# A change to a kernel

A Trainium2 kernel in raw Bass. Each change is traced through the code before it is run; then its result is given, and at the end why.

## The inputs

From the reference program:

~~~python
D_MODEL = 1024
BATCH = 1
SEQ = 256
DEPTH = 2
LRU_WIDTH = D_MODEL // 2
LRU_HEADS = 8
LRU_HEAD_DIM = LRU_WIDTH // LRU_HEADS
CONV_WIDTH = 4
LRU_C = 8.0
RWKV_WIDTH = D_MODEL // 2
RWKV_HEAD_DIM = 64
RWKV_HEADS = RWKV_WIDTH // RWKV_HEAD_DIM
DECAY_LORA = 64
AAA_LORA = 64
GATE_LORA = 128
RWKV_IN = 3 * RWKV_WIDTH + DECAY_LORA + AAA_LORA + GATE_LORA
EVEN_IN = 2 * LRU_WIDTH + RWKV_IN
GN_EPS = 64e-5
DIFF_HEAD_DIM = 64
DIFF_HEADS = D_MODEL // (2 * DIFF_HEAD_DIM)
DIFF_V_DIM = 2 * DIFF_HEAD_DIM
QKV_DIM = 2 * DIFF_HEADS * 2 * DIFF_HEAD_DIM + DIFF_HEADS * DIFF_V_DIM
ROPE_DIM = DIFF_HEAD_DIM // 4
ROPE_THETA = 500000.0
Q_BLOCK = 128
FFN_DIM = 2816
N_EXPERTS = 8
TOP_K = 2
EXPERT_DIM = 3584
RMS_EPS = 1e-6
F32 = jnp.float32
HEAD_DIM = 64
H_MLA = 8
H_MOBA = 8
MLA_WIDTH = H_MLA * HEAD_DIM
MOBA_WIDTH = H_MOBA * HEAD_DIM
D_MIX = MLA_WIDTH + MOBA_WIDTH
Q_LORA = 256
KV_LORA = 128
NOPE_DIM = 64
ROPE_DIM_2 = 32
V_DIM = HEAD_DIM
QK_DIM = NOPE_DIM + ROPE_DIM_2
def setup_inputs(seed=0):
    out = dict(first_inputs(seed))
    for name, value in second_inputs(seed + 1).items():
        if name != "x":
            out[name + "_2"] = value
    return out
def setup_inputs(seed=0):
    import zlib
    import numpy as np
    out = dict(_drawn_inputs(seed))
    spreads = {}
    factors = {'e_gate_a_b': 8.0,
     'e_gate_x_b': 8.0,
     'e_k_k': 5.003,
     'e_k_a': 2.867,
     'e_gn_w': 3.784,
     'e_gn_b': 3.861,
     'o_k_norm': 3.204,
     'o_lambda_q1': 2.719,
     'o_subln': 4.035,
     'norm_g_2': 8.0,
     'b_ada_2': 8.0,
     'mla_q_norm_g_2': 8.0,
     'mla_w_uq_2': 2.847,
     'mla_kv_norm_g_2': 8.0,
     'mla_q_g_2': 8.0,
     'mla_k_g_2': 8.0,
     'moba_q_g_2': 8.0,
     'moba_k_g_2': 8.0,
     'rel_bias_2': 4.944}
    for name, (base, spread) in spreads.items():
        noise = np.random.default_rng([zlib.crc32(name.encode()), seed]).standard_normal(out[name].shape)
        drawn = base * np.exp(spread * noise) if base else spread * noise
        out[name] = __import__('jax').numpy.asarray(drawn.astype(out[name].dtype))
    for name, factor in factors.items():
        out[name] = (out[name] * factor).astype(out[name].dtype)
    return out
~~~

## The kernel

This version passes the check below. Parts that the changes do not touch are left out, as marked.

~~~python
import math
from contextlib import ExitStack
import numpy as np
import concourse.bass as bass
from concourse import mybir
F32 = mybir.dt.float32
F32R = mybir.dt.float32r
I32 = mybir.dt.int32
U32 = mybir.dt.uint32
ALU = mybir.AluOpType
ACT = mybir.ActivationFunctionType
AX = mybir.AxisListType.X
P = 128
T = 256
TT = T // P
D = 1024
KD = D // P
BANK = 512
# ... lines 19 to 25 left out
NE = 8
# ... lines 27 to 29 left out
ITEMS = NE + 3
# ... lines 31 to 128 left out
def make_plan():
    plan = Plan()
    add = plan.add
    def norm(tag, half=None, by="vvvv"):
        for u in range(4) if half is None else (2 * half, 2 * half + 1):
# ... lines 134 to 232 left out
    def chunk(c, m):
        add(("qkv", c, m), "av"[m], {0: 4, 3: 4, 4: 6, 5: 6}.get(c, 0) + m)
# ... lines 235 to 278 left out
    for l in range(DEPTH2):
        for u in range(4):
            add((("h", l), "xT", u), "v", 4 + u)
        def z_chunk(c):
            for m in range(TT):
                add(("z", l, c, m), {1: "vv", 5: "aa"}.get(c, "av")[m],
# ... lines 285 to 326 left out
class Halves:
# ... lines 328 to 335 left out
        self.before = []
# ... lines 337 to 351 left out
    def add(self, name, dims, src, fill):
# ... lines 353 to 357 left out
        self.row(name, dims, src, pair[1], pair, ("fill", fill) if fill is not None else ("half", self.firsts))
# ... lines 359 to 362 left out
def make_halves(I):
# ... lines 364 to 366 left out
    for c in W_IN_ORDER:
        n = min(BANK, EVEN_IN - c * BANK)
        halves.over_k(("w_in", c), I["e_w_in"][0], c * BANK, n, ("w_in", (c * BANK + n) // 256 - 1))
    halves.place([head] + base)
    for j in range(2):
        for c in range(2):
            src = I["e_w_out"][0][j * W:(j + 1) * W, c * BANK:(c + 1) * BANK].rearrange("(k p) n -> p k n", p=P)
            halves.add(("w_out", c, j), [KD // 2, BANK], src, ("w_out", c, TT - 1) if j else None)
    halves.place(FFN_PAIRS + base + [head])
    for c in range(len(FFN_CHUNKS) + 1):
        if c < len(FFN_CHUNKS):
            for kind, src in (("G", "e_ffn_gate"), ("Up", "e_ffn_up")):
                halves.over_k((kind, c), I[src][0], FFN_CHUNKS[c][0], FFN_CHUNKS[c][1], (kind, c, TT - 1))
        for n in range(2 if c else 0):
            at, pw = FFN_CHUNKS[c - 1]
            src = I["e_ffn_down"][0][at:at + pw, n * BANK:(n + 1) * BANK]
# ... lines 383 to 386 left out
    for c in QKV_ORDER:
        halves.over_k(("qkv", c), I["o_w_qkv"][0], c * BANK, BANK, ("qkv", c, TT - 1))
    for j in range(2):
        for c in range(2):
            src = I["o_w_o"][0][j * W:(j + 1) * W, c * BANK:(c + 1) * BANK].rearrange("(k p) n -> p k n", p=P)
# ... lines 392 to 394 left out
    for l in range(DEPTH2):
        halves.place(([head, b0, z0, b1, z1, head, b0, z0, b1, z1, head, b0, b1],
                      [z0, z1, b0, b1, head, z0, z1, b0, b1, head, z0, b0, b1])[l])
        for c in Z_ORDER:
            c0, n = (0, HEAD0) if c == 0 else (HEAD0 + (c - 1) * BANK, BANK)
            if c == 4:
                pair = halves.next_pair()
                halves.row(("up_q", l), [2, 768], I["mla_w_uq_2"][l].rearrange("(k p) n -> p k n", p=P),
                           pair[1], pair[1:], ("fill", ("up", l, 1, TT - 1)))
                halves.row(("up_kv", l), [1, 1024], I["mla_w_ukv_2"][l].rearrange("(k p) n -> p k n", p=P),
                           pair[0], pair[:1], ("fill", ("up", l, 3, TT - 1)))
            halves.over_k(("z", l, c), I["w_in_2"][l], c0, n, ("z", l, c, TT - 1))
        halves.place([head] + base)
        for j in (1, 0):
            for c in range(2):
                src = I["w_out_2"][l][j * W:(j + 1) * W, c * BANK:(c + 1) * BANK].rearrange("(k p) n -> p k n", p=P)
                halves.add(("wo2", l, c, j), [KD // 2, BANK], src, None if j else ("w_out", l, c, TT - 1))
    return halves
PARAM_ROWS = [("e_ln_mix", 8), ("e_ln_ffn", 8), ("o_ln_mix", 8), ("o_ln_ffn", 8), ("e_conv_w", 16),
# ... lines 414 to 425 left out
NROWS = [sum(n for _, n in r) for r in (PARAM_ROWS, PARAM_ROWS_2)]
NPARAM = P + NROWS[1]
# ... lines 428 to 441 left out
class Chain:
    def __init__(self, eng, own):
        self.eng, self.own, self.made = eng, own, {}
    def __call__(self, instruction, to=None):
        sem = self.own if to is None else to
        self.made[sem.num] = self.made.get(sem.num, 0) + 1
        instruction.then_inc(sem, 1)
        self.eng.wait_ge(sem, self.made[sem.num])
    def twice(self, instruction, sem):
        self.made[sem.num] = self.made.get(sem.num, 0) + 2
        instruction.then_inc(sem, 2)
        self.eng.wait_ge(sem, self.made[sem.num])
    def once_more(self, sem):
        self.made[sem.num] += 1
        self.eng.sem_inc(sem, 1)
def build(nc, I, consts, buckets, out):
    halves = make_halves(I)
    scratch = nc.dram_tensor("bias_rows", (NE, P * BIAS_ROW), F32, kind="Internal").ap()
    ctx = ExitStack()
    with ctx:
        def sb(name, shape, dt=F32):
            return ctx.enter_context(nc.sbuf_tensor(name, shape, dt))
        def sem(name):
            return ctx.enter_context(nc.semaphore(name))
# ... lines 466 to 469 left out
        CST = sb("CST", [P, NCONST])
        aligned(8192)
        X = sb("X", [P, TT, D])
# ... lines 473 to 475 left out
        XT = sb("XT", [P, KD, T])
        YT = sb("YT", [P, KD, T])
        BIAS = sb("BIAS", [P, NE, T])
        big_base = nc.sbuf_base
        assert xn_base % 8192 == 0 and xt_base % 8192 == 0 and big_base % 8192 == 0
        BIG = sb("BIG", [P, 12288 + 25930])
        PRM = sb("PRM", [P, NPARAM])
        GAINS = sb("GAINS", [P, 1024])
        ROUTER = sb("ROUTER", [P, KD, NE])
        POS = sb("POS", [P, 2 * TT], I32)
        SM = sb("SM", [P, 768])
        IX = sb("IX", [P, TT, 8], U32)
        ITEM = sb("ITEM", [1, 16], I32)
        bank = ctx.enter_context(nc.psum_tensor("bank", [P, 8 * BANK], F32))
        banks = [bank[:, i * BANK:(i + 1) * BANK] for i in range(8)]
        def R(at, n):
            assert at + n <= 25930
            return BIG[:, 12288 + at:12288 + at + n]
        def cst(name):
            at, n = WHERE[name]
            return CST[:, at:at + n]
        def prm(name, i=0):
            at = PARAM_AT[name] + i
            return PRM[:, at:at + 1]
        small_at = [0]
        def small(n):
            small_at[0] += n
            assert small_at[0] <= 768
            return SM[:, small_at[0] - n:small_at[0]]
        IDENT = cst("ident")
        filled = sem("bank_filled")
        emptied = {"a": sem("bank_emptied_by_scalar"), "v": sem("bank_emptied_by_vector"),
                   "e": sem("scores_read_by_scalar")}
        raw_loaded = [sem(f"weight_load{i}_landed") for i in range(LOADS)]
        high_ready = sem("weight_half_high_ready")
        low_ready = sem("weight_half_low_ready")
        first_half_used = sem("first_weight_half_used")
        x_high = sem("x_high_ready")
        y_low = sem("mixer_result_low_ready")
        ada_loaded = [sem(f"ada_slot{i}_loaded") for i in range(ADA_SLOTS)]
        ada_used = sem("ada_slot_used")
# ... lines 517 to 523 stand in the diff
        lru_w_cleared = sem("lru_gate_weights_cleared")
        lru_w_loaded = sem("lru_gate_weights_loaded")
        small_loaded = sem("small_inputs_loaded")
        bias_saved = sem("bias_rows_saved")
        bias_loaded = sem("bias_loaded")
        bias_ready = sem("bias_rows_ready")
        moe_gain_loaded = sem("moe_gain_loaded")
        squares = sem("squares_ready")
# ... lines 532 to 538 stand in the diff
        qk_built = sem("mla_keys_built")
        diff_squares = sem("diff_squares_ready")
        diff_sums = sem("diff_sums_ready")
        diff_roots = sem("diff_inverse_norms_ready")
        diff_ready = sem("diff_queries_and_keys_ready")
        o_scaled = sem("o_of_half_the_heads_ready")
        mla_ready = sem("mla_queries_and_keys_ready")
        g_done = sem("gpsimd_done")
        lam_abs = sem("lambda_abs_ready")
        lam_exp = sem("lambda_exp_ready")
        gates_ready = sem("lru_gates_ready")
        decay_arg = sem("lru_decay_arg_ready")
        decay_ready = sem("lru_decay_ready")
        root_arg = sem("lru_root_arg_ready")
        root_ready = sem("lru_root_ready")
        shifted = sem("shifted_ready")
        lora_in = sem("lora_inputs_ready")
        lora_out = sem("lora_gates_ready")
        cum_ready = sem("cumulated_decay_ready")
        exps_ready = sem("decay_exps_ready")
        key_squares = sem("key_squares_ready")
        key_roots = sem("key_inverse_norms_ready")
        shift_scaled = sem("unshifted_part_ready")
        chunk_ops = sem("chunk_operands_ready")
        inverse_in = sem("inverse_operands_ready")
        values_summed = sem("next_state_terms_of_values_summed")
        gn_ready = sem("group_norm_ready")
        bonus_shifted = sem("bonus_with_norm_shift_ready")
        gn_var = sem("group_variance_ready")
        gn_root = sem("group_root_ready")
        yT_ready = sem("mixer_result_ready")
        angles = sem("angles_ready")
        sines = sem("sines_ready")
        lam_dots = sem("lambda_dots_ready")
        lam_exps = sem("lambda_exps_ready")
        qk_sums = sem("qk_sums_ready")
        qk_squares = sem("qk_squares_ready")
        qk_roots = sem("qk_roots_ready")
        qk_ready = sem("qk_ready")
        maxima = sem("score_maxima_ready")
        exps = sem("score_exps_ready")
# ... lines 580 to 596 left out
        m_loaded = [sem(f"expert_slot{i}_loaded") for i in range(E_SLOTS)]
# ... lines 598 to 607 left out
        out_saved = sem("out_saved")
# ... lines 609 to 791 left out
        gate_d = I["o_moe_gate"].rearrange("l e (k p) f -> p (l e) k f", p=P)
        up_d = I["o_moe_up"].rearrange("l e (k p) f -> p (l e) k f", p=P)
        down_d = I["o_moe_down"].rearrange("l e (k p) d -> p (l e) k d", p=P)
# ... lines 795 to 810 left out
        for c in range(EC + 1):
# ... lines 812 to 814 left out
            if c == 0:
                for n in range(2):
                    for m in range(TT):
                        E_PLAN.add(("Y", m, n), "v")
# ... lines 819 to 846 left out
        def e_wait_taken(eng, it, name):
            i = E_PLAN.index[name]
            eng.wait_ge(m_emptied[E_PLAN.by[i]], e_count(it, E_PLAN.by[i], i))
# ... lines 850 to 857 left out
        def e_load(sp, expert, q):
            kind, c, j = E_TILES[q]
            at = sum(E_CHUNKS[:c])
            k = 2 if kind == "Dn" else 2048 // E_CHUNKS[c]
            if kind == "Dn":
                src = down_d[:, bass.ds(expert, 1), at // P + 2 * j:at // P + 2 * j + 2, :]
            else:
                w = gate_d if kind == "G" else up_d
                src = w[:, bass.ds(expert, 1), k * j:k * j + k, at:at + E_CHUNKS[c]]
            dst = half(q % E_SLOTS).rearrange("p (l k n) -> p l k n", l=1, k=k)
            sp.dma_start(dst, src).then_inc(m_loaded[q % E_SLOTS], 16)
        def e_loads(sp, it, expert, first):
            for q in range(first, N_SPLIT):
                if q >= E_SLOTS:
                    e_tile_used(sp, it + 1, q - E_SLOTS)
                else:
                    e_tile_used(sp, it, q - E_SLOTS + N_SPLIT)
                e_load(sp, expert, q)
        def expert_loads(sp):
            wait_used(sp, halves.index["qkv", QKV_ORDER[5], 1])
            for q in range(2):
                e_load(sp, 0, q)
            for c in range(2):
                wait_used(sp, halves.index["w_o", c, 0])
                for q in (2 * c + 2, 2 * c + 3):
                    e_load(sp, 0, q)
            e_load(sp, 0, 6)
            e_loads(sp, 0, 0, E_SLOTS)
            sp.wait_ge(items_ready, 1)
            sp.wait_ge(items_all, 1)
            n = sp.value_load(ITEM[0:1, 12:13], min_val=NE, max_val=ITEMS)
            with sp.Fori(1, n) as it:
                e_loads(sp, it, sp.value_load(ITEM[0:1, bass.ds(it, 1)], min_val=0, max_val=NE - 1), 0)
            return n
        def half(i):
            return BIG[:, i * HALF_TILE:(i + 1) * HALF_TILE]
        def e_tile(eng, it, name):
            q = E_TILES.index(name)
            eng.wait_ge(m_loaded[q % E_SLOTS], it * (16 * TURNS) + 16 * (q // E_SLOTS + 1))
            return half(q % E_SLOTS)
        def bc(a, axis, shape):
# ... lines 899 to 905 stand in the diff
                    sp.wait_ge(yT_ready, 1)
                elif name == ("qkv", QKV_ORDER[2], 0):
                    sp.wait_ge(filled, PLAN.filled(("hT", len(FFN_CHUNKS) - 1, 1)))
                elif name == ("qkv", QKV_ORDER[2], 1):
                    sp.wait_ge(filled, PLAN.filled(("Dn", len(FFN_CHUNKS) - 1, 1, 1)))
                elif name == ("z", 0, 0, 0):
                    n_items = expert_loads(sp)
                    e_tile_used(sp, n_items, N_SPLIT - E_SLOTS + 1)
                elif name == ("z", 0, 0, 1):
                    e_tile_used(sp, n_items, N_SPLIT - E_SLOTS + 3)
                elif name == ("z", 0, 2, 1):
                    e_tile_used(sp, n_items, N_SPLIT - E_SLOTS + 5)
                elif name == ("z", 1, 0, 0):
                    sp.wait_ge(filled, PLAN.filled(("pair", 0, "scores", 7, 1)))
                if i >= LOADS:
                    wait_landed(sp, i - LOADS)
                if halves.before[i] is not None:
                    wait_used(sp, halves.before[i])
                dst = BIG[:, at:at + dims[0] * dims[1]].rearrange("p (k n) -> p k n", k=dims[0])
# ... lines 925 to 933 stand in the diff
            for half, n in enumerate(NROWS):
                pool.dma_start(ROWS[0:n, half * P:half * P + P], I[f"rows{half}"]).then_inc(rows_loaded, 16)
            def inverse_root(n):
                pool.wait_ge(mean_square, n + 1)
                g.tensor_tensor(out=s_rs[n], in0=s_ms[n], in1=s_half[:, 0:2], op=ALU.pow).then_inc(inverse_rms, 1)
            def diff_root(hf, q):
                n = 2 * hf + q
                pool.wait_ge(diff_sums, n + 1)
                a = s_qk[:, 16 * n:16 * n + 16]
                g.tensor_tensor(out=a, in0=a, in1=s_half, op=ALU.pow).then_inc(diff_roots, 1)
            def o_root(hf):
                pool.wait_ge(o_sums, hf + 1)
                a = v3(s_mean, TT)[:, :, 4 * hf:4 * hf + 4]
                g.tensor_tensor(out=a, in0=a, in1=v3(s_half[:, 0:8], TT), op=ALU.pow).then_inc(o_roots, 1)
            g.memset(s_half, -0.5).then_inc(rows_cleared, 1)
            pool.wait_ge(rows_cleared, 1)
            inverse_root(0)
            loads = [(POS[:, 0:2 * TT], I["pos"].rearrange("s m p -> p (s m)")),
                     (GAINS[:, :], I["gains"].partition_broadcast(P)), (WLA, I["lora"]), (WG2, I["e_g2"][0]),
                     (s_relb[0:32, :], I["rel_bias_2"]), (BUCK[0:32, :], buckets),
                     (ROUTER[:, :, :], I["o_router"][0].rearrange("(k p) e -> p k e", p=P))]
            for dst, src in loads:
                pool.dma_start(dst, src, allow_slow_non_contiguous=True).then_inc(small_loaded, 16)
            assert len(loads) == N_SMALL
            g.memset(R(24112, 1024), 0.0).then_inc(lru_w_cleared, 1)
            g.memset(LX[:, :, 0:CONV - 1], 0.0).then_inc(rows_cleared, 1)
            g.memset(EPP[:, :, :, 0:1], 1.0).then_inc(rows_cleared, 1)
            pool.wait_ge(lru_w_cleared, 1)
            for dst, name in ((GAW, "e_gate_a_w"), (GXW, "e_gate_x_w")):
                src = I[name][0].rearrange("(c h) i j -> h i c j", h=2)
                for h in range(2):
                    pool.dma_start(dst[64 * h:64 * h + 64, :, 64 * h:64 * h + 64], src[h])\
                        .then_inc(lru_w_loaded, 16)
            wait_taken(pool, "bias")
            rows = scratch.rearrange("h (q i) -> h q i", q=P)
            pool.dma_start(rows, ROWB[0:NE, :].unsqueeze(1).broadcast_to([NE, P, BIAS_ROW])).then_inc(bias_saved, 16)
            pool.wait_ge(bias_saved, 16)
            pool.wait_ge(lru_done, 1)
            pool.dma_start(BIAS[:, :, :], bass.AP(scratch.tensor, 127, [[BIAS_ROW - 1, P], [P * BIAS_ROW, NE], [1, T]]))\
                .then_inc(bias_loaded, 16)
            inverse_root(1)
            def modulation_weights(first, end):
                for q in range(first, end):
# ... lines 977 to 979 left out
                    for h in range(2):
                        l, n0 = divmod(i * ADA_W + h * 1024, 3 * D)
                        src = I["w_ada_2"][l][k * P:(k + 1) * P, n0:n0 + 1024]
# ... lines 983 to 987 left out
            for hf in range(2):
                diff_root(hf, 0)
                diff_root(hf, 1)
            pool.wait_ge(diff_ready, 2)
            pool.dma_start(GMOE, I["o_ln_ffn"][0].partition_broadcast(P)).then_inc(moe_gain_loaded, 16)
# ... lines 993 to 998 left out
        def _(pe):
            mm = nc.tensor.matmul
            def x_columns(tag, n):
                for u in (2 * n, 2 * n + 1):
                    b = fill(pe, (tag, "xT", u))
                    for k in range(2):
                        for m in range(TT):
                            d = 2 * u + k
                            last = nc.tensor.transpose(b[:, (2 * k + m) * P:(2 * k + m + 1) * P],
                                                       X[:, m, d * P:(d + 1) * P], IDENT)
                    last.then_inc(filled, 1)
            def x_scaled(n, tag):
                pe.wait_ge(rms_diag, n)
                for u in range(4):
                    b = fill(pe, (tag, "xT", u))
                    for k in range(2):
                        for m in range(TT):
                            d = 2 * u + k
                            last = mm(b[:, (2 * k + m) * P:(2 * k + m + 1) * P],
                                      X[:, m, d * P:(d + 1) * P], DIAG[:, m, :], start=True, stop=True)
# ... lines 1019 to 1075 left out
            pe.wait_ge(ident_loaded, 16)
            pe.wait_ge(rows_loaded, 16 * 2)
            b = fill(pe, "params")
            for half, n in enumerate(NROWS):
                last = nc.tensor.transpose(b[:, half * P:half * P + n], ROWS[0:n, half * P:half * P + P],
# ... lines 1081 to 1438 left out
            def heads_to_channels(hf):
                pe.wait_ge(diff_ready, hf + 1)
                for u in range(4 * hf, 4 * hf + 4):
                    b = fill(pe, ("qkT", u))
                    for j in range(2):
                        at = u % 4 // 2 * D + (4 * hf + u % 2 * 2 + j) * P
# ... lines 1445 to 1448 left out
                for u in (4 * hf + 2, 4 * hf + 3):
# ... lines 1450 to 1555 left out
            def scattered(it):
                for n in range(2):
                    for m in range(TT):
                        b = e_fill(pe, it, ("Y", m, n))
# ... lines 1560 to 1565 left out
            def item(it, first=False):
# ... lines 1567 to 1588 left out
                def expert_down(c, tiles):
                    e_wait_taken(pe, it, ("hT", c, halves_of(c) - 1))
# ... lines 1591 to 1601 left out
                def expert_hidden(c):
                    for h in range(halves_of(c)):
                        b = e_fill(pe, it, ("hT", c, h))
                        e_wait_taken(pe, it, ("Up", c, h))
# ... lines 1606 to 1634 left out
            n_items = pe.value_load(ITEM[0:1, 12:13], min_val=NE, max_val=ITEMS)
            with pe.Fori(1, n_items) as it:
                item(it)
            pe.wait_ge(m_emptied["v"], n_items * E_BY["v"] + E_BY["v"])
            pe.sem_inc(m_filled, 2)
            scattered(n_items)
            pe.wait_ge(x_ready, 1)
# ... lines 1642 to 1759 left out
        def _(v):
# ... lines 1761 to 1766 left out
                v.wait_ge(squares, n + 1)
                V(stt(s_ms[n], s_ss[n][:, 0, :], 1e-6, s_ss[n][:, 1, :], ADD, ADD), mean_square)
            def diagonal(n):
                mean_squares(n)
                v.wait_ge(inverse_rms, n + 1)
                V(ts(DIAG[:, 0, :], IDENT, s_rs[n][:, 0:1], None, MUL))
                V(ts(DIAG[:, 1, :], IDENT, s_rs[n][:, 1:2], None, MUL), rms_diag)
            lows, x_lows = [0], [0]
            def low(n=1):
                for g in range(lows[0], min(lows[0] + n, len(halves.split))):
                    whole = raw(v, halves.split[g])
                    n_ = whole.shape[1]
                    v.wait_ge(high_ready, g + 1)
                    high_at, low_at = halves.pairs[g]
                    V(tt_(WM[low_at][:, 0:n_], whole, WM[high_at][:, 0:n_].bitcast(F32), SUB), low_ready)
                    lows[0] = g + 1
            def gemm(tiles, evacuate, splits):
                for c in range(tiles):
                    if 2 * c < splits:
                        low()
                    evacuate(c)
                    if 2 * c + 1 < splits:
                        low()
            def x_out(tag, gain=None, shift=None, units=range(4)):
                for u in units:
                    b = take(v, tag + (u,))
                    x_lows[0] += 1
                    v.wait_ge(x_high, x_lows[0])
                    if gain is None:
                        d2 = slice(2 * u, 2 * u + 2)
                        V(tt_(XTL[:, d2, :], b.rearrange("p (g t) -> p g t", g=2), XTH[:, d2, :].bitcast(F32), SUB), ev)
                        continue
                    for k in range(2):
                        i = 2 * u + k
                        src = b[:, k * T:(k + 1) * T]
                        to = ev if k else None
                        if shift is None:
                            V(stt(XTL[:, i, :], src, gain(i), XTH[:, i, :].bitcast(F32), MUL, SUB), to)
                        else:
                            V(ts(XT[:, i, :], src, gain(i), shift(i), MUL, ADD))
                            V(tt_(XTL[:, i, :], XT[:, i, :], XTH[:, i, :].bitcast(F32), SUB), to)
# ... lines 1808 to 1820 stand in the diff
            V(ts(s_l[0], lam_, -1.0, None, MUL))
            V(tt_(s_l[1], s_l[0], lam_, ALU.max), lam_abs)
            V(ts(s_subg, prm("o_subln"), 1.0 - LAMBDA_INIT, None, MUL))
            low()
            x_out(("mix0", "xT"), lambda i: prm("e_ln_mix", i), units=(0, 1))
            low()
            x_out(("mix0", "xT"), lambda i: prm("e_ln_mix", i), units=(2, 3))
            low()
            def softplus():
                v.wait_ge(lam_exp, 1)
                V(ts(s_l[3], s_l[2], 2.0, None, ADD))
                V(d.reciprocal(s_l[3], s_l[3]))
                V(tt_(s_l[3], s_l[2], s_l[3], MUL))
                V(tt_(s_l[4], s_l[3], s_l[3], MUL))
                V(ts(s_l[5], s_l[4], 1.0 / 19, None, MUL))
                for k in (17, 15, 13, 11, 9, 7, 5, 3):
                    V(stt(s_l[5], s_l[5], 1.0 / k, s_l[4], ADD, MUL))
                V(stt(s_l[5], s_l[5], 1.0, s_l[3], ADD, MUL))
                V(ts(s_l[0], s_l[0], 0.0, 8.0, ALU.max, MUL))
                V(stt(s_l[5], s_l[5], 16.0, s_l[0], MUL, ADD))
            def rotations():
                v.wait_ge(small_loaded, 16 * N_SMALL)
                v.wait_ge(const_loaded, 16)
                V(d.tensor_copy(s_posf, POS[:, :]))
                for i, (at, w, f) in enumerate(((0, 8, "freq1"), (8, 8, "freq1"), (16, 16, "freq2"), (32, 16, "freq2"))):
                    V(ts(s_ang[:, at:at + w], cst(f), s_posf[:, i:i + 1], None, MUL))
                r, rc, k_ = s_ang[:, 0:48], s_ang[:, 48:96], s_turn
                V(ts(k_, r, 1.0 / TWO_PI, None, MUL))
                V(ts(k_, k_, 12582912.0, None, ADD))
                V(ts(k_, k_, 12582912.0, None, SUB))
                c1, c2 = 6.28125, 0.0019350051879882812
                for c in (c1, c2, TWO_PI - c1 - c2):
                    V(stt(r, k_, -c, r, MUL, ADD))
                V(ts(rc, r, math.pi / 2, None, ADD))
                V(ts(k_, rc, math.pi, -TWO_PI, ALU.is_gt, MUL))
                V(tt_(rc, rc, k_, ADD))
                V(ts(s_ang, s_ang, 3.1415925, -3.1415925, ALU.min, ALU.max), angles)
            def lambdas():
                lams = G_LAM.rearrange("p (a b w) -> p a b w", a=2, b=2)
                prod = YT[:, 7, 0:128].rearrange("p (a w) -> p a w", a=2)
                V(tt_(prod, lams[:, :, 0, :], lams[:, :, 1, :], MUL))
# ... lines 1862 to 2102 left out
            def down(c, n):
                for m in range(TT):
                    x = X[:, m, n * BANK:(n + 1) * BANK]
# ... lines 2106 to 2138 left out
            x1 = X[:, 0, BANK:]
            V(tt_(x1, x1, take(v, ("Dn", last_c, 1, 0)), ADD), ev)
            x_out(("mix1", "xT"), lambda i: prm("o_ln_mix", i), units=(0, 1))
            x1 = X[:, 1, BANK:]
# ... lines 2143 to 2168 left out
            def sums(hf, q):
                v.wait_ge(diff_squares, 2 * hf + q + 1)
                a = s_qk[:, 32 * hf + 16 * q:32 * hf + 16 * q + 16]
# ... lines 2172 to 2176 left out
            def turned(hf, q):
                x = QKVB[:, :, q * D + hf * BANK:q * D + (hf + 1) * BANK].rearrange("p m (g w) -> p m g w", w=64)
# ... lines 2179 to 2184 left out
            def scaled(hf):
                v.wait_ge(diff_roots, 2 * hf + 2)
                keys = QKVB[:, :, D + hf * BANK:D + (hf + 1) * BANK].rearrange("p m (g w) -> p m g w", w=64)
                roots = v3(s_qk[:, 32 * hf + 16:32 * hf + 32], TT)
                V(tt_(keys, keys, bc(roots, 3, [P, TT, 8, 64]), MUL))
            def heads_out(hf):
                for u in (4 * hf + 1, 4 * hf + 3):
                    b = take(v, ("qkT", u)).rearrange("p (g t) -> p g t", g=2)
                    V(ts(QKT[hf][:, 2 * (u % 4):2 * (u % 4) + 2, :], b, prm("qk_columns", u % 4 // 2), None, MUL), ev)
# ... lines 2194 to 2218 left out
            def o_sums_of(hf):
                v.wait_ge(o_squares, 4 * hf + 4)
                a = v3(s_mean, TT)[:, :, 4 * hf:4 * hf + 4]
                s0 = s_sum0[:, :, 4 * hf:4 * hf + 4]
                V(stt(s_eps, s0, 1e-6, s0, MUL, MUL))
                V(stt(a, a, 1.0 / P, s_eps, MUL, ADD), o_sums)
            def o_norm(hf):
                v.wait_ge(o_roots, hf + 1)
                a = v3(s_mean, TT)[:, :, 4 * hf:4 * hf + 4]
                o = OA[:, :, hf * BANK:(hf + 1) * BANK].rearrange("p m (g w) -> p m g w", w=P)
# ... lines 2229 to 2295 left out
            for m in range(TT):
                V(tt_(XN[:, m, :], X[:, m, :], GMOE, MUL), moe_gained)
# ... lines 2298 to 2300 left out
            def lows_of(it):
                split = [0]
                def low_through(q):
                    for q in range(split[0], min(q + 1, N_SPLIT)):
                        v.wait_ge(w_high, it * N_SPLIT + (q + 1))
                        tt_(E_WL[q % E_SLOTS], half(q % E_SLOTS), E_WH[q % E_SLOTS].bitcast(F32), SUB).then_inc(w_low, 1)
# ... lines 2307 to 2367 left out
            def result_added(it):
                for n in range(2):
                    for m in range(TT):
                        comb = comb_before[:, m, bass.ds(it, 1)]
                        x = X[:, m, n * BANK:(n + 1) * BANK]
                        stt(x, e_take(v, it, ("Y", m, n)), comb, x, MUL, ADD).then_inc(me, 1)
# ... lines 2374 to 2376 left out
            def item(it, low_through, first=False):
# ... lines 2378 to 2386 left out
                for c in range(EC):
# ... lines 2388 to 2400 left out
                    for h in range(halves_of(c)):
                        b = e_take(v, it, ("Up", c, h))
                        e_wait_taken(v, it, ("G", c, h))
# ... lines 2404 to 2409 left out
            n_items = v.value_load(ITEM[0:1, 12:13], min_val=NE, max_val=ITEMS)
            with v.Fori(1, n_items) as it:
                item(it, lows_of(it))
            low()
            result_low(n_items)
            result_added(n_items)
            V(d.memset(s_junk, 0.0), v_ended)
            v.sem_inc(x_ready, 1)
            low()
            for l in range(DEPTH2):
                V(stt(s_gs, s_mod[:, 24 * l + 8:24 * l + 16], 1.0, prms("norm_g_2", 8, 8 * l), ADD, MUL), mod_ready)
                diagonal(4 + l)
# ... lines 2422 to 2529 left out
                        V(d.tensor_copy(GATE[1][:, n * BANK:(n + 1) * BANK], take(v, ("mod_gate", 1, n))), ev)
                z_out(2)
                low()
                rope_tables()
                low()
                z_out(3)
                moba_sums()
                mla_out()
                moba_scaled()
                mla_keys()
                low()
                low()
                z_out(4)
                low()
                mla_scaled()
                low()
                for u in range(1, 8, 2):
                    b = take(v, ("mlaT", l, u)).rearrange("p (g t) -> p g t", g=2)
                    V(ts(QKT2[0:96, 2 * u:2 * u + 2, :], b[0:96], prm("mla_columns", 2 * l + u // 4)[0:96], None, MUL), ev)
                masked(0)
                masked(1)
                for m in range(TT):
                    V(d.tensor_copy(ZB[:, m, ZG:ZG + BANK], take(v, ("z", l, 1, m))), ev)
                for u in range(UNITS + 1):
                    if u < UNITS - 2:
                        masked(u + 2)
                    if u:
                        values_out(u - 1)
                    if u in (1, 2):
                        low()
                    elif u == 4:
                        wait_taken(v, ("z", l, 5, 1))
                        heads_gated(512, ZGB)
                    elif u == 6:
                        x_out(("yT", l), units=(2, 3))
                v.wait_ge(mla_gate, l + 1)
                heads_gated(0, ZG)
                x_out(("yT", l), units=(0, 1))
                def gated_sum(c):
                    for m in range(TT):
# ... lines 2570 to 2576 stand in the diff
                gated_sum(1)
                low()
        @block.scalar
        def _(act):
# ... lines 2581 to 2588 stand in the diff
                for u in units:
                    b = take(act, tag + (u,))
                    if gain is None:
                        A(f(XTH[:, 2 * u:2 * u + 2, :], b.rearrange("p (g t) -> p g t", g=2), ACT.Copy), x_high)
                        continue
                    for k in range(2):
                        i = 2 * u + k
                        A(f(XTH[:, i, :], b[:, k * T:(k + 1) * T], ACT.Copy if shift is None else ACT.Identity,
                            bias=0.0 if shift is None else shift(i), scale=gain(i)), x_high if k else None)
            highs = [0]
            def high(n=1):
                for g in range(highs[0], min(highs[0] + n, len(halves.split))):
                    whole = raw(act, halves.split[g])
                    A(f(WM[halves.pairs[g][0]][:, 0:whole.shape[1]], whole, ACT.Copy), high_ready)
                    highs[0] = g + 1
            def gemm(tiles, evacuate, splits):
                for c in range(tiles):
                    if 2 * c < splits:
                        high()
                    evacuate(c)
                    if 2 * c + 1 < splits:
                        high()
# ... lines 2611 to 2620 stand in the diff
            high()
            act.wait_ge(rows_cleared, 3)
            def unshifted(c):
                for u in w_in_units(c):
                    b = take(act, ("w_in", u))
                    for i in range(2):
                        k = 2 * u - 8 + i
                        A(f(PS[:, k, :], b[:, i * T:(i + 1) * T], ACT.Copy, scale=s_omm[:, k:k + 1]),
                          shift_scaled if i else None)
            def sigmoids(name, to, biases):
                for u in range(4):
                    b = take(act, (name, u))
                    for j in range(2):
                        c = 2 * (u % 2) + j
                        A(f(to[u // 2][:, c, :], b[:, j * T:(j + 1) * T], ACT.Sigmoid, bias=prm(biases[u // 2], c)),
                          ea if j else None)
            def token_rows(u):
                A(f((TMK, TMT, TMV)[u // 2][:, u % 2, :], take(act, ("by_token", u)), ACT.Copy), ea)
            high()
            act.wait_ge(lam_abs, 1)
            A(f(s_l[2], s_l[1], ACT.Exp, scale=-1.0), lam_exp)
            for u in range(2):
                b = take(act, ("w_in", u)).rearrange("p (c t) -> p c t", c=2)
                A(f(LX[:, 2 * u:2 * u + 2, CONV - 1:CONV - 1 + T], b, ACT.Copy), ea)
            high()
            unshifted(5)
            high()
            act.wait_ge(shifted, 1)
            A(f(TWX[0:64, :], PS[0:64, 12, :], ACT.Tanh), lora_in)
            A(f(SXG, PS[:, 13, :], ACT.Sigmoid), lora_in)
            sigmoids("lora", (TMP, KB), ("e_w0", "e_a0"))
            high()
            for c in range(4):
                A(f(KT[:, c, :], KB[:, c, :], ACT.Identity, scale=prm("e_k_a", c), bias=s_omka[:, c:c + 1]))
            high()
            act.wait_ge(cum_ready, 1)
            per_chunk = CW.rearrange("p c (k t) -> p c k t", t=HALF)
            A(f(EP, per_chunk, ACT.Exp, scale=-math.exp(-0.5)), exps_ready)
            A(f(EN, CW, ACT.Exp, scale=math.exp(-0.5)), exps_ready)
            unshifted(3)
            high()
# ... lines 2662 to 2678 left out
            A(f(s_cc, PRM[:, PARAM_AT["c_2"]:PARAM_AT["c_2"] + KD], ACT.Silu), c_silu)
# ... lines 2680 to 2732 left out
            x_squares(1, 0)
            high()
            wait_taken(act, ("w_out", 1, 1))
            x_squares(1, 1)
# ... lines 2737 to 2763 left out
            x_squares(2, 0)
            high()
            wait_taken(act, ("Dn", last_c, 1, 1))
            x_squares(2, 1)
# ... lines 2768 to 2781 left out
            def head_squares(hf, q):
                c = 2 * q + hf
                wait_taken(act, ("qkv", c, 1))
                A(f(SQ[:, q], QKVB[:, :, c * BANK:(c + 1) * BANK], ACT.Square), diff_squares)
            def heads_out(hf):
                for u in (4 * hf, 4 * hf + 2):
                    b = take(act, ("qkT", u)).rearrange("p (g t) -> p g t", g=2)
                    A(f(QKT[hf][:, 2 * (u % 4):2 * (u % 4) + 2, :], b, ACT.Copy, scale=prm("qk_columns", u % 4 // 2)), ea)
# ... lines 2790 to 2857 left out
            def highs_of(it):
                split = [0]
                def high_through(q):
                    for q in range(split[0], min(q + 1, N_SPLIT)):
                        act.wait_ge(m_loaded[q % E_SLOTS], it * (16 * TURNS) + 16 * (q // E_SLOTS + 1))
                        f(E_WH[q % E_SLOTS], half(q % E_SLOTS), ACT.Copy).then_inc(w_high, 1)
# ... lines 2864 to 2868 left out
            x_squares(3, 0)
            first_highs(0)
            wait_taken(act, ("w_o", 1, 1))
            x_squares(3, 1)
# ... lines 2873 to 2886 left out
                    b = take_bank(u).rearrange("p (k s) -> p k s", k=4)
                    f(XGH[:, 4 * u:4 * u + 4, :], b, ACT.Copy).then_inc(xg_high, 1)
            def result_high(it):
                act.wait_ge(down_done, it * N_DOWN + N_DOWN)
                for n in range(2):
                    f(YEH[:, n, :], banks[E_BANKS + n][:, :], ACT.Copy).then_inc(ye_high, 1)
            x_bank = [banks[E_PLAN.index[("XG", u)] % E_BANKS][:, :] for u in range(2)]
            act.wait_ge(m_filled, E_N)
            x_high_part(lambda u: x_bank[u])
            def item(it, high_through, first=False):
                def hidden_high(c):
                    for h in range(halves_of(c)):
                        b = e_take(act, it, ("hT", c, h)).rearrange("p (k s) -> p k s", k=4)
                        f(E_HTH[:, h], b, ACT.Copy).then_inc(xh_high, 1)
                high_through(2)
                if not first:
                    result_high(it)
                for c in range(EC):
                    if c:
                        high_through(e_at("G", c) + 2)
                        hidden_high(c - 1)
                    high_through(e_at("G", c) + 3)
                    for h in range(halves_of(c)):
                        b = e_take(act, it, ("G", c, h))
                        if c:
                            e_wait_taken(act, it, ("Up", c - 1, h))
                        f(E_SIL[:, h, :], b, ACT.Silu).then_inc(me, 1)
                    if c == 0:
                        high_through(e_at("G", 0) + 4)
                        b = e_take(act, it, "PT")[:, 0:T].rearrange("p (m t) -> p m t", m=TT)
                        f(E_PT, b, ACT.Copy).then_inc(me, 1)
                high_through(e_at("Up", EC - 1) + 3)
                x_high_part(lambda u: e_take(act, it, ("XG", u)))
                high_through(e_at("Dn", EC - 2, 1) + 3)
                hidden_high(EC - 1)
                high_through(N_SPLIT)
            item(0, first_highs, first=True)
            act.wait_ge(items_ready, 1)
            n_items = act.value_load(ITEM[0:1, 12:13], min_val=NE, max_val=ITEMS)
            with act.Fori(1, n_items) as it:
                item(it, highs_of(it))
# ... lines 2928 to 2943 stand in the diff
                def z_out(c):
                    c0, n = (0, HEAD0) if c == 0 else (HEAD0 + (c - 1) * BANK, BANK)
                    if c == 4:
                        A(f(MOBA_V[0][:, :, 1:65], v3(take(act, ("z", l, c, 0)), 8), ACT.Copy), ea)
                        return
                    for m in range(TT if c == 5 else 1):
                        A(f(ZB[:, m, c0:c0 + n], take(act, ("z", l, c, m))[:, 0:n],
                            ACT.Silu if c == 5 else ACT.Copy), ea)
                def moba_squares(q):
                    wait_taken(act, ("z", l, 2 + q, 1))
                    A(f(MSQ[q], ZB[:, :, ZQ + 512 * q:ZQ + 512 * q + 512], ACT.Square), qk_squares if q else None)
                def exponentials(u):
                    g = u % 4
                    act.wait_ge(maxima, UNITS * (l + 1) + u + 1)
                    if u >= 2:
                        act.wait_ge(filled, PLAN.filled(("pair", l, "weightsT", u - 2, 1)))
                    for c in range(2):
                        for m in range(TT):
                            at, w = 2 * (u % 2) * BANK + c * BANK + m * P, (m + 1) * P
                            q = 16 * m + 2 * g + c
                            A(f(EE2[:, u % 2, c, m * P:m * P + w], bank[:, at:at + w], ACT.Exp,
                                bias=s_nm3[:, u % 2, c, m:m + 1], scale=s_qk[:, q:q + 1] if u >= 4 else 1.0),
                              exps if (c, m) == (1, 1) else None)
                    act.sem_inc(emptied["e"], 2)
                def weights_out(u):
                    for c in range(2):
                        b = take(act, ("pair", l, "weightsT", u, c))[:, 0:3 * P].rearrange("p (k q) -> p k q", k=3)
                        if u >= 2 and c == 0:
                            act.wait_ge(filled, PLAN.filled(("pair", l, "values", u - 2)))
                        A(f(PT2[:, u % 2, c], b, ACT.Copy), ea)
                high()
                z_out(0)
                high()
                wait_taken(act, ("z", l, 0, 1))
                for i, (c0, n, m) in enumerate(((0, 256, 0), (0, 256, 1), (ZC, 128, 0), (ZC, 128, 1))):
                    A(f(SCR2[:, 0:n], ZB[:, m, c0:c0 + n], ACT.Square, accum_out=s_qk[:, i:i + 1]),
                      qk_squares if i == 3 else None)
                root(3 * l + 1, qk_sums, qk_roots, s_qk[:, 0:4])
                high()
                z_out(2)
# ... lines 2984 to 3059 left out
~~~

## The check

Each version is built for the chip and then run in the instruction-level simulator with its race detector on. The run must end, and the outputs must be finite and agree with the reference within bounds. A version can fail by a data race, a semaphore race, a deadlock, NaN or inf, wrong values, a read of memory that it has not written, or a refusal by the build. The simulator fills memory that was never written with NaN and refuses most reads of bytes that still belong to an earlier tile.

## Change 1, to the kernel above

~~~diff
--- before.py
+++ after.py
@@ -517,7 +517,7 @@
         ident_loaded = sem("ident_loaded")
         v_done = sem("vector_done")
         a_done = sem("scalar_done")
-        x_loaded = sem("x_loaded")
+        x_loaded = [sem(f"x_part{i}_loaded") for i in range(2 * TT)]
         const_loaded = sem("consts_loaded")
         rows_loaded = sem("param_rows_loaded")
         rows_cleared = sem("rows_cleared")
@@ -532,7 +532,8 @@
         mean_square = sem("mean_square_ready")
         inverse_rms = sem("inverse_rms_ready")
         rms_diag = sem("inverse_rms_diagonal_ready")
-        x_half = sem("x_half_ready")
+        x_part = sem("x_part_of_hybrid_layer_ready")
+        params_copied = sem("parameter_columns_copied")
         x_ready = sem("x_ready")
         conv_ready = sem("conv_ready")
         lru_done = sem("lru_done")
@@ -899,7 +900,10 @@
             return a.unsqueeze(axis).broadcast_to(shape)
         @block.sync
         def _(sp):
-            sp.dma_start(X[:, :, :], I["x"][0].rearrange("(m p) d -> p m d", p=P)).then_inc(x_loaded, 16)
+            for c in range(2):
+                for m in range(TT):
+                    sp.dma_start(X[:, m, c * BANK:(c + 1) * BANK], I["x"][0][m * P:(m + 1) * P, c * BANK:(c + 1) * BANK])\
+                        .then_inc(x_loaded[TT * c + m], 16)
             sp.dma_start(CST[:, 0:P], consts[:, 0:P]).then_inc(ident_loaded, 16)
             for i, (name, dims, src, at) in enumerate(halves.rows):
                 if name == ("G", 0, 0):
@@ -925,9 +929,12 @@
                 sp.dma_start(dst, src).then_inc(raw_loaded[i % LOADS], 16)
                 if i == 1:
                     sp.dma_start(CST[:, P:], consts[:, P:]).then_inc(const_loaded, 16)
-            sp.wait_ge(x_ready, 3)
-            sp.dma_start(out[0].rearrange("(m p) d -> p m d", p=P), X[:, :, :]).then_inc(out_saved, 16)
-            sp.wait_ge(out_saved, 16)
+            for c in range(2):
+                for m in range(TT):
+                    sp.wait_ge(x_part, 2 * TT + TT * c + m + 1)
+                    sp.dma_start(out[0][m * P:(m + 1) * P, c * BANK:(c + 1) * BANK], X[:, m, c * BANK:(c + 1) * BANK])\
+                        .then_inc(out_saved, 16)
+            sp.wait_ge(out_saved, 16 * 2 * TT)
         @block.gpsimd
         def _(pool):
             g = nc.gpsimd
@@ -1808,13 +1815,15 @@
             def add_row(name, c, m):
                 x = X[:, m, c * BANK:(c + 1) * BANK]
                 V(tt_(x, x, take(v, name + (c, m)), ADD), ev)
+            v.wait_ge(ident_loaded, 16)
+            diagonal(0)
             b = take(v, "params")
-            V(d.tensor_copy(PRM[:, 0:NROWS[0]], b[:, 0:NROWS[0]]))
+            V(d.tensor_copy(PRM[:, 0:NROWS[0]], b[:, 0:NROWS[0]]), params_copied)
             V(d.tensor_copy(PRM[:, P:P + NROWS[1]], b[:, P:P + NROWS[1]]), ev)
+            V.once_more(params_copied)
             PAR = PRM[:, :]
             def prms(name, n, i=0):
                 return PAR[:, PARAM_AT[name] + i:PARAM_AT[name] + i + n]
-            diagonal(0)
             lam_ = prms("e_lru_lambda", 4)
             V(ts(s_omka, prms("e_k_a", 4), -1.0, 1.0, MUL, ADD))
             V(ts(s_omm, prms("e_shift_mu", CT_RW), -1.0, 1.0, MUL, ADD))
@@ -2570,7 +2579,7 @@
                         tmp = SCR2
                         V(tt_(tmp, GATE[l][:, c * BANK:(c + 1) * BANK], take(v, ("w_out", l, c, m)), MUL), ev)
                         x = X[:, m, c * BANK:(c + 1) * BANK]
-                        V(tt_(x, x, tmp, ADD), {(0, 1): x_half, (1, 1): x_ready}.get((c, m)))
+                        V(tt_(x, x, tmp, ADD), x_part)
                 low(2)
                 gated_sum(0)
                 low()
@@ -2581,8 +2590,9 @@
             A = Chain(act, a_done)
             f = nc.scalar.activation
             ea = emptied["a"]
-            def x_squares(n, half):
+            def x_squares(n, half, added=lambda m: None):
                 for m in range(TT):
+                    added(m)
                     A(f(JUNK, X[:, m, half * BANK:(half + 1) * BANK], ACT.Square, scale=1.0 / 32,
                         accum_out=s_ss[n][:, half, m:m + 1]), squares if (half, m) == (1, 1) else None)
             def x_out(tag, gain=None, shift=None, units=range(4)):
@@ -2611,10 +2621,10 @@
             def root(n, ready, to, a):
                 act.wait_ge(ready, n)
                 A(f(a, a, ACT.Sqrt), to)
-            act.wait_ge(x_loaded, 16)
-            x_squares(0, 0)
-            x_squares(0, 1)
+            for hf in range(2):
+                x_squares(0, hf, lambda m, n=hf: act.wait_ge(x_loaded[TT * n + m], 16))
             high()
+            act.wait_ge(params_copied, 2)
             x_out(("mix0", "xT"), lambda i: prm("e_ln_mix", i), units=(0, 1))
             high()
             x_out(("mix0", "xT"), lambda i: prm("e_ln_mix", i), units=(2, 3))
@@ -2928,16 +2938,12 @@
             high()
             result_high(n_items)
             high()
-            e_wait_taken(act, n_items, ("Y", 1, 0))
-            x_squares(4, 0)
-            e_wait_taken(act, n_items, ("Y", 1, 1))
-            x_squares(4, 1)
+            for hf in range(2):
+                x_squares(4, hf, lambda m, n=hf: e_wait_taken(act, n_items, ("Y", m, n)))
             for l in range(DEPTH2):
                 if l:
-                    act.wait_ge(x_half, 1)
-                    x_squares(5, 0)
-                    act.wait_ge(x_ready, 2)
-                    x_squares(5, 1)
+                    for hf in range(2):
+                        x_squares(5, hf, lambda m, n=hf: act.wait_ge(x_part, TT * n + m + 1))
                 act.wait_ge(mod_ready, l + 1)
                 x_out((("h", l), "xT"), lambda i: s_gs[:, i:i + 1], lambda i: s_mod[:, 24 * l + i:24 * l + i + 1])
                 high()
~~~

### Trace

1. Hunks in order.
 - `x_loaded`: one semaphore becomes a list of 2·TT = 4.
 - `x_half` is replaced by `x_part`, and `params_copied` is new.
 - SP input: one DMA of X becomes four of [128, 512].
 - SP output: one DMA becomes four, gated by `x_part`, with a final wait of 64 on `out_saved`.
 - Vector start: `ident_loaded` wait added, `diagonal(0)` moved ahead of the copies into PRM, and `params_copied` raised twice.
 - `gated_sum`: every add increments `x_part`.
 - `x_squares` gains a callback `added(m)`.
 - Scalar start: four `x_loaded` waits, plus `params_copied` 2 before `x_out`.
 - Scalar norms 4 and 5: finer waits on ("Y", m, n) and on `x_part`.

2. Input DMAs. The index is `TT * c + m`: (c,m) = (0,0)→0, (0,1)→1, (1,0)→2, (1,1)→3. Destination `X[:, m, c*512:(c+1)*512]` is [128, 512], and the source rows m·128.. by columns c·512.. have the same shape. Together they cover 256×1024 with no overlap. Each DMA owns its semaphore and is waited at 16. The Trainium skill's page on DMA warns that DMAs in flight on one semaphore can fill each other's count, and that only the full 16 means the data landed. Separate semaphores meet that warning.

3. Scalar side of the input. The loop hf=0,1 and m=0,1 waits on `x_loaded[TT*n+m]` with n bound to hf, so 0,1,2,3. `x_squares(0, hf, ...)` reads `X[:, m, half*BANK:...]`, the same part each time. `n=hf` in the lambda is a default, so the `n` of `x_squares` cannot capture it. `squares` is incremented only at (1,1), as before, after all four waits and after the chained earlier squares. A later reader of X behind `squares` 1 therefore sees all parts. PE reads X for mix0 through `pe.wait_ge(rms_diag, n)` in `x_scaled`; the line that calls it is left out. A printed use of the old scalar `x_loaded` elsewhere does not occur.

4. Can `diagonal(0)` read IDENT before it lands? The old order got this through PE's `ident_loaded` wait and the params take. Now `v.wait_ge(ident_loaded, 16)` stands directly in front, and `CST[:, 0:P]` is the DMA that raises it. The value 16 is the full count.

5. Does the moved `diagonal(0)` make a cycle? Vector waits `squares` 1 from scalar, which needs only the x loads. Vector writes `s_ms[0]` and raises `mean_square` to 1. Pool's `inverse_root(0)` waits that, preceded on Pool by the row DMAs and the `s_half` memset with its own wait. Pool needs nothing from PRM. Vector gets `inverse_rms` 1, writes DIAG, and raises `rms_diag` to 1. PE fills "params" after `ident_loaded` and `rows_loaded`, neither depending on vector's copy. Scalar, after `high()`, stops at `params_copied` 2, while vector at that point waits only for `ident_loaded` (a DMA that SP issues without a wait), `squares` (already given), Pool and PE. No loop forms. The bank ledger is intact: `diagonal` increments only `mean_square`, `v_done` and `rms_diag`, so the order of `ev` increments is unchanged.

6. PRM readers. Formerly scalar's `x_out` read `prm("e_ln_mix", i)` after an xT bank that followed `rms_diag`, which followed the copies. That implied order is gone. What replaces it: the first copy goes through `V(..., params_copied)` to 1 and vector waits for 1; the second through `ev` and vector waits for that; then `V.once_more(params_copied)` issues `sem_inc`, giving 2. A sequencer increment is not a completion signal for an unfinished engine instruction, according to the Trainium skill on PSUM; here the chain has already waited for both completions. `act.wait_ge(params_copied, 2)` closes the new gap. Values `s_omm` and `s_omka` are read after `act.wait_ge(lam_abs, 1)`, and vector computes lam_abs after both.

7. What else hung on the old order? `mean_square` 1 used to follow the params copies, hence PE's reading of ROWS. Pool's small DMAs and its memsets of `R(24112, 1024)`, LX and EPP come after `inverse_root(0)`, and now can precede the transposes of ROWS. The same goes for vector's write of DIAG. Is ROWS placed on any of those bytes? The definitions of ROWS, DIAG, LX, EPP, WLA and BUCK are left out. An overlap would be a data race; nothing printed shows one. This remains an open place without evidence either way.

8. `x_part` counts. Layer 0: `gated_sum(0)` m=0,1 gives 1,2; `gated_sum(1)` gives 3,4. Layer 1 gives 5,6,7,8. Scalar norm 5 waits TT·n+m+1 = 1,2,3,4 for parts (0,0),(0,1),(1,0),(1,1): matched. SP waits 4+2c+m+1 = 5,6,7,8: matched. All increments are vector's, each followed by a chain wait, so a threshold names one add. Layer 1's add into a part comes after norm 5's squares have fed the whole layer, through `diagonal(5)`.

9. Removed increments of `x_ready`. It now reaches only 1, by `v.sem_inc(x_ready, 1)`. Printed waits: `pe.wait_ge(x_ready, 1)`, satisfied. SP's wait for 3 and scalar's for 2 are removed in the diff. Lines 1642 to 1759 of PE are left out; the later norm's matmuls are ordered by `rms_diag` in `x_scaled` without `x_ready`.

10. Norm 4. E_PLAN adds ("Y", m, n) with n outside and m inside, and `result_added` runs the same order, incrementing after the `stt` that writes X. New waits are (0,0),(1,0),(0,1),(1,1); parts `X[:, m, n*BANK:]` agree with half = n. The old code waited only the second of each pair, so each new threshold is one count finer on the same ledger. Scalar reading part m=0 while vector writes m=1 touches disjoint columns.

11. Output. Four DMAs read disjoint parts after thresholds 5 to 8, to disjoint parts of `out`. The shared `out_saved` is waited only at 16·4 = 64, the total, so no partial count is mistaken. Semaphores grow by 4 (three for `x_loaded`, one for `params_copied`); the list total cannot be formed from the printed lines.

12. Weighing. Every printed wait matches its increments and no cycle was found. The riskiest new access is scalar's read of PRM in `x_out`, closed by `act.wait_ge(params_copied, 2)`. The residual risk is a shared placement of ROWS with bytes that Pool or vector may now write earlier, which would be a data race. The forecast is that the version passes.

Verdict before the run: it passes the check (chance of passing: 74 in 100).

### Result

The version passed the check. It also gave the right result on a Trainium2 chip.

## Why change 1 passed

A near version failed with a data race:

~~~text
RaceCondition: Single-core race (core 0)
READ(CST) without proper synchronization with prior op WRITE(CST) that updates ident_loaded to 16, but this READ only waited on ident_loaded >= 0. The prior op is SDMA packets on HWDGE queue of SP (qSPDynamicHW) engines 0,1,2,3,4,5,6,7,8,9,10,11,12,13,14,15 (#4 on engine 0).
Prior Instruction I-105 :  SP DMACopy out=[dt.float32@CST_set:[[1888, 128], [1, 128]]] in=[dt.float32@in_const_table_set:[[1888, 128], [1, 128]]] queue=qSPDynamicHW mode=Copy oob_is_err=True cce_op=AluOpType.bypass single_packet=False ant_dge_precooked=True  update:S[ident_loaded]+=16
[cut]
~~~

From that version to this one:

~~~diff
--- before.py
+++ after.py
@@ -534,4 +534,5 @@
         rms_diag = sem("inverse_rms_diagonal_ready")
         x_part = sem("x_part_of_hybrid_layer_ready")
+        params_copied = sem("parameter_columns_copied")
         x_ready = sem("x_ready")
         conv_ready = sem("conv_ready")
@@ -1815,8 +1816,10 @@
                 x = X[:, m, c * BANK:(c + 1) * BANK]
                 V(tt_(x, x, take(v, name + (c, m)), ADD), ev)
+            v.wait_ge(ident_loaded, 16)
             diagonal(0)
             b = take(v, "params")
-            V(d.tensor_copy(PRM[:, 0:NROWS[0]], b[:, 0:NROWS[0]]))
+            V(d.tensor_copy(PRM[:, 0:NROWS[0]], b[:, 0:NROWS[0]]), params_copied)
             V(d.tensor_copy(PRM[:, P:P + NROWS[1]], b[:, P:P + NROWS[1]]), ev)
+            V.once_more(params_copied)
             PAR = PRM[:, :]
             def prms(name, n, i=0):
@@ -2622,4 +2625,5 @@
                 x_squares(0, hf, lambda m, n=hf: act.wait_ge(x_loaded[TT * n + m], 16))
             high()
+            act.wait_ge(params_copied, 2)
             x_out(("mix0", "xT"), lambda i: prm("e_ln_mix", i), units=(0, 1))
             high()
~~~

The place most easily broken is the move of `diagonal(0)` ahead of `take(v, "params")`. Before the change, vector took the params bank first. PE fills that bank only after `pe.wait_ge(ident_loaded, 16)`, so vector's read of IDENT was ordered behind the constants DMA through PE. After the move that path is gone. The added `v.wait_ge(ident_loaded, 16)` directly in front restores the order, at the full 16 which, by the Trainium skill's page on DMA, is the only value that says all data landed.

The near version lacks that line. Its message names the write, the DMA into CST that raises `ident_loaded` to 16, and a read of CST that "only waited on ident_loaded >= 0". The message is cut before it names a reading instruction; likely it is one of the two `V(ts(DIAG[...], IDENT, ...))`.

The same diff adds `params_copied`. The move also removed the order between the copies into PRM and scalar's `x_out`, which reads `prm("e_ln_mix", i)`. One increment on the first copy and `V.once_more` after the second, each copy already waited for by the chain, give 2 for `act.wait_ge(params_copied, 2)`. No run shows that part failing alone: not run.

The deciding rule, that a read moved ahead of the only wait or bank take that ordered it needs a new wait in front, comes from the message and the code.

The trace in hindsight. Step 4 decided it: it asked whether the moved `diagonal(0)` reads IDENT early and closed that with the `ident_loaded` wait; step 6 did the same for PRM. Recounted, `x_part` reaches 4 after layer 0 and 8 after layer 1, `out_saved` reaches 64, and four semaphores are added net, `x_half` being replaced by `x_part`. Step 7 rested on left-out definitions of ROWS, DIAG and others; the pass settles its doubt for the checker, and the correct chip run shows no harm there. Steps 3 and 9 also leaned on left-out PE lines, and step 11's semaphore total could not be formed; the build accepted it. Step 12 named the PRM read as riskiest, while the near version's message concerns the read of IDENT.

To carry over. When a block is moved ahead of a wait or a bank take, list every DMA-loaded or copied operand that was ordered only through it, on the moving engine and on engines downstream, and find the new wait for each.
